# A change to a kernel

A Trainium2 kernel in raw Bass. Each change is traced through the code before it is run; then its result is given, and at the end why.

## The inputs

From the reference program:

~~~python
D_MODEL = 1024
BATCH = 1
SEQ = 256
DEPTH = 2
GRID_W = 64
CTX_LEN = 256
RET_HEADS = 4
RET_DK = 128
RET_DV = 256
RET_CHUNK = 128
RET_GAMMA_EXP0 = 5
NA_HEADS = 8
NA_DH = 64
NA_KH_MAX = 8
NA_KW = 16
FOU_GROUPS = 4
FOU_DG = 128
N_BRANCH = 3
D_FF = 2816
ROPE_BASE = 10000.0
LN_EPS = 1e-6
RET_QK_W = RET_HEADS * RET_DK
RET_V_W = RET_HEADS * RET_DV
NA_W = NA_HEADS * NA_DH
FOU_W = FOU_GROUPS * FOU_DG
SPLIT_SIZES = (RET_QK_W, RET_QK_W, RET_V_W, RET_V_W, NA_W, NA_W, NA_W, FOU_W, N_BRANCH * D_MODEL)
SPLIT_POINTS = tuple(sum(SPLIT_SIZES[:i + 1]) for i in range(len(SPLIT_SIZES) - 1))
D_IN = sum(SPLIT_SIZES)
DEEPNORM_ALPHA = (2 * DEPTH) ** 0.25
DEEPNORM_BETA = (8 * DEPTH) ** -0.25
kernel_name = 'hybrid_retention_natten_fnet_prefix_trunk'
~~~

The reference program's inputs, by name, type and shape:

~~~text
x: float32 [1, 256, 1024]
c: float32 [1, 1024]
ctx: float32 [1, 256, 1024]
c_ctx: float32 [1024]
ada_w: float32 [2, 1024, 9216]
ada_b: float32 [2, 9216]
ln_w: float32 [2, 3, 1024]
ln_b: float32 [2, 3, 1024]
ffa_w1: float32 [2, 1024, 2816]
ffa_w3: float32 [2, 1024, 2816]
ffa_w2: float32 [2, 2816, 1024]
mix_w_in: float32 [2, 1024, 8192]
ret_decay_logit: float32 [2, 2, 4]
ret_gn_w: float32 [2, 1024]
ret_gn_b: float32 [2, 1024]
ret_w_out: float32 [2, 1024, 1024]
na_rpb: float32 [2, 8, 15, 31]
na_w_out: float32 [2, 512, 1024]
fou_w_out: float32 [2, 512, 1024]
mix_w_o: float32 [2, 1024, 1024]
ffb_w1: float32 [2, 1024, 2816]
ffb_w3: float32 [2, 1024, 2816]
ffb_w2: float32 [2, 2816, 1024]
~~~

## The kernel

This version passes the check below. Parts that the changes do not touch are left out, as marked.

~~~python
import itertools
from contextlib import ExitStack
import concourse.bass as bass
from concourse import mybir
F32 = mybir.dt.float32
F32R = mybir.dt.float32r
ALU = mybir.AluOpType
ACT = mybir.ActivationFunctionType
AXX = mybir.AxisListType.X
P = 128
D = 1024
KD = D // P
SEQ = CTX = 256
TOK = SEQ + CTX
NT = TOK // P
LT = SEQ // P
DEPTH = 2
FF = 2816
KF = FF // P
GRID_W = 64
ROWS = SEQ // GRID_W
RH, DK, DV = 4, 128, 256
NH, DH = 8, 64
FG = 4
RPB_R, RPB_C = 15, 31
TAB = 128
EPS = 1e-6
ALPHA = float((2 * DEPTH) ** 0.25)
C_RQ, C_RK, C_RV, C_RG = 0, 512, 1024, 2048
C_NQ, C_NK, C_NV, C_FU, C_GT = 3072, 3584, 4096, 4608, 5120
RING = 4
TAIL = RING
UN = 1024
FFN_IT = KF // 2
SUBS = 3 * DEPTH
AR = 2
FFN_ADA = (2, 1, 1, 2, 1, 1, 0) * 3 + (0,)
N_FIRST = 2 * KD
N_FFN = FFN_IT * 4
def plan():
    at, u = {}, 0
    def put(name, n):
        nonlocal u
        at[name] = u
        u += n
    put("first", N_FIRST)
    for l in range(DEPTH):
        put(("w13", 3 * l), N_FFN)
        put(("w2", 3 * l), KF)
        put(("ret_in", l), 4 * 4)
        put(("rv", l), 8)
        put(("fu", l), 4)
        put(("na_in", l), 2 * 4)
        put(("nv", l), 4)
        put(("merge", l), 8 * 5)
        put(("wo", l), 8)
        put(("w13", 3 * l + 2), N_FFN)
        put(("w2", 3 * l + 2), KF)
    at["end"] = u
    return at
def trunk(nc, io, out):
    AT = plan()
    END = AT["end"]
    ctx = ExitStack()
    with ctx:
        def sem(name):
            return ctx.enter_context(nc.semaphore(name))
        def sb(name, shape, dt=F32, scope=ctx):
            return scope.enter_context(nc.sbuf_tensor(name, shape, dt))
        ps = ctx.enter_context(nc.psum_tensor("ps", [P, 8, 512], F32))
# ... lines 71 to 83 left out
        c2 = sb("c2", [P, 2, KD])
# ... lines 85 to 93 left out
        raw = sb("raw", [P, RING, UN])
# ... lines 95 to 102 left out
        def transition(scope):
            return (sb("lnw" + scope.tag, [P, D], scope=scope), sb("lnb" + scope.tag, [P, D], scope=scope),
                    sb("tA" + scope.tag, [P, 2, D], scope=scope), sb("tB" + scope.tag, [P, NT, D], scope=scope))
# ... lines 106 to 151 left out
        tab = nc.dram_tensor("rpb_table", [DEPTH, NH, RPB_R, TAB], F32).ap()
        loaded = [sem(f"loaded{i}") for i in range(RING)]
        w_rounded, w_split, unit_done = sem("w_rounded"), sem("w_split"), sem("unit_done")
        c_in, ident_in, const_in, pad_zero, pad_in, tab_in, dist_in, dft_in, adab_in = [
            sem(n) for n in ("c_in", "ident_in", "const_in", "pad_zero", "pad_in", "tab_in", "dist_in", "dft_in", "adab_in")]
        x_in, tables_set, c_sig, c_silu = [sem(n) for n in ("x_in", "tables_set", "c_sig", "c_silu")]
        lg_abs, lg_exp, lg_ready = sem("lg_abs"), sem("lg_exp"), sem("lg_ready")
        ada_loaded = [sem(f"ada_loaded{i}") for i in range(AR)]
        ada_step, adab_turned, adab_copied, adab_ready = [sem(n) for n in ("ada_step", "adab_turned", "adab_copied", "adab_ready")]
        gbias_in, first_mm, ada_mm, gate_ready, mods_ready = [sem(n) for n in ("gbias_in", "first_mm", "ada_mm", "gate_ready", "mods_ready")]
# ... lines 162 to 181 left out
        def tiles(i):
            return NT if i < SUBS - 2 else LT
        def htiles(i):
            return NT if i < SUBS - 1 else LT
        def post0(i):
            return sum(tiles(j) for j in range(i))
        def pre0(i):
            return sum(htiles(j) for j in range(i))
        def y0(i):
            return sum(tiles(j) - 1 for j in range(i))
        def width(i):
            return tiles(i) * P
        def mid(l):
            return TOK if l < DEPTH - 1 else SEQ
        ffns = [i for i in range(SUBS) if i % 3 != 1]
        def ff0(i):
            return KF * ffns.index(i)
        def stage0(i):
            return sum(KF if j % 3 != 1 else KD for j in range(i))
        IN_A = 28
        r_items = [[(h, s) for h in range(RH) for s in range(2 if l < DEPTH - 1 else 1)] for l in range(DEPTH)]
        n_items = [[(h, s, q) for h in range(NH) for s in range(2 if l < DEPTH - 1 else 1) for q in range(LT)]
                   for l in range(DEPTH)]
        f_items = [[(gr, s) for gr in range(FG) for s in range(2 if l < DEPTH - 1 else 1)] for l in range(DEPTH)]
        r0 = [0, len(r_items[0])]
        n0 = [0, len(n_items[0])]
        f0 = [0, len(f_items[0])]
        N_CONST = 10
        SCORE_BANKS = (0, 1, 6)
        def streams(i):
            return 2 if tiles(i) == NT else 1
        def early(l):
            return 2 // (len(r_items[l]) // RH)
        def key_n(item):
            return TOK if item[1] == 0 else CTX
        def chunks(i):
            return [(i, 2)] + ([(i + 1, 0), (i + 1, 1)] if i + 1 < SUBS else [])
        def ada0(i):
            return KD * sum(len(chunks(j)) for j in range(i))
        def gate_halves(i):
            return 2 * sum(streams(j) for j in range(i))
        def chunk_streams(s, w):
            return streams(s) if w == 2 else htiles(s) // LT
        def ada_sums(i):
            return gate_halves(i) + 2 * i
        MERGE_ADA = KD + 2
        ada_ops = list(itertools.accumulate((chunk_streams(s, w) for i in range(SUBS) for s, w in chunks(i) for _ in range(KD)),
                                            initial=0))
        def load_bias(queue, l, h):
            for r in range(ROWS):
                row = (l * NH + h) * RPB_R + 7 - r
                src = bass.AP(tab.tensor, offset=row * TAB, ap=[[1, GRID_W], [TAB, ROWS], [1, GRID_W]])
                part = (r % 2) * GRID_W
                queue.dma_start(bias[part:part + GRID_W, h % 2, r // 2, :].rearrange("p (r c) -> p r c", r=ROWS), src)\
                     .then_inc(bias_in[h % 2], 16)
        block = ctx.enter_context(nc.Block())
        @block.sync
        def _(sp):
            def unit(u, src):
                if u >= N_FIRST + RING:
                    sp.wait_ge(w_split, u - RING + 1)
                elif u >= RING:
                    sp.wait_ge(unit_done, u - RING + 1)
                s = u % RING
                k = src.shape[1]
                sp.dma_start(raw[:, s, :].rearrange("p (k n) -> p k n", k=k), src).then_inc(loaded[s], 16)
            def ada_load(i, n):
                s, w = chunks(i)[n // KD]
                kt, m = n % KD, ada0(i) + n
                if m >= AR:
                    sp.wait_ge(ada_step, ada_ops[m - AR + 1])
                sp.dma_start(araw[:, m % AR, :], io["ada_w"][s // 3, kt * P:(kt + 1) * P, bass.ds((s % 3 * 3 + w) * D, D)])\
                  .then_inc(ada_loaded[m % AR], 16)
            def gate_bias(i):
                if i:
                    sp.wait_ge(gate_ready, gate_halves(i))
                c = (i % 3 * 3 + 2) * D
                sp.dma_start(gbias[:], io["ada_b"][i // 3, c:c + D].partition_broadcast(P)).then_inc(gbias_in, 16)
            def rows(w, c0, n, k0=0, k1=KD):
                return w[k0 * P:k1 * P, bass.ds(c0, n)].rearrange("(k p) n -> p k n", p=P)
            sp.dma_start(c2[:, 0, :], io["c"].rearrange("a (k p) -> p (a k)", p=P), allow_slow_non_contiguous=True).then_inc(c_in, 16)
            sp.dma_start(c2[:, 1, :], io["c_ctx"].rearrange("(k p) -> p k", p=P), allow_slow_non_contiguous=True).then_inc(c_in, 16)
            for u in range(N_FIRST):
                unit(u, rows(io["ada_w"][0], u * P, P))
            def ln_params(i, T):
                lnw, lnb = T[0], T[1]
                if i % 3 == 1:
                    sp.wait_ge(unit_done, AT["wo", i // 3])
                elif i >= 1:
                    sp.wait_ge(ff_mul, 2 + ff0(i) + 1)
                sp.dma_start(lnw[:], io["ln_w"][i // 3, i % 3].partition_broadcast(P)).then_inc(ln_in, 16)
                sp.dma_start(lnb[:], io["ln_b"][i // 3, i % 3].partition_broadcast(P)).then_inc(ln_in, 16)
            def ffn(i):
                l, w = i // 3, "ffa" if i % 3 == 0 else "ffb"
                w1, w3, w2 = io[w + "_w1"][l], io[w + "_w3"][l], io[w + "_w2"][l]
                u = AT["w13", i]
                gate_bias(i)
                n_ada = KD * len(chunks(i))
                issued = 0
                for p in range(KF):
                    unit(u + 2 * p, rows(w1, p * P, P))
                    upto = min(n_ada, sum(FFN_ADA[:max(p - 4, 0)]) + AR)
                    for n in range(issued, upto):
                        ada_load(i, n)
                    issued = upto
                    unit(u + 2 * p + 1, rows(w3, p * P, P))
# ... lines 288 to 340 left out
            for t in range(LT):
                sp.wait_ge(x_ready, post0(SUBS - 1) + t + 1)
                sp.dma_start(out[0, t * P:(t + 1) * P, :], x[:, t, :]).then_inc(stored, 16)
            sp.wait_ge(stored, 16 * LT)
        @block.scalar
        def _(act):
            A = nc.scalar
            def rounded(u):
                if u >= END:
                    return
                s = u % RING
                act.wait_ge(loaded[s], 16 * (u // RING + 1))
                act.wait_ge(unit_done, u - RING + 1)
                A.activation(wh[:, s, :], raw[:, s, :], ACT.Copy).then_inc(w_rounded, 1)
            def norm(i, tB, u):
                def pre_scale(t):
                    act.wait_ge(pre_rstd, pre0(i) + t + 1)
                    A.activation(tB[:, t], x[:, t], ACT.Identity, scale=mv[:, 1, t, 2:3],
                                 bias=mv[:, 1, t, 3:4]).then_inc(pre_norm, 1)
                def modulate(t):
                    act.wait_ge(h_turned, pre0(i) + t + 1)
                    y = ps[:, 2 * t:2 * t + 2].rearrange("p a n -> p (a n)").rearrange("p (k n) -> p k n", k=KD)
                    s = t // LT
                    for k in range(KD):
                        ins = A.activation(tB[:, t, k * P:(k + 1) * P], y[:, k], ACT.Identity, scale=modT[:, i % 2, 1, k, s:s + 1],
                                           bias=modT[:, i % 2, 0, k, s:s + 1])
                    ins.then_inc(h_mod, 1)
                def round_h(t):
                    if t < NT - 1:
                        act.wait_ge(h_mod, (NT - 1) * i + t + 1)
                    else:
                        act.wait_ge(h_mod_last, i + 1)
                    A.activation(hh[:, :, t * P:(t + 1) * P], tB[:, t].rearrange("p (k n) -> p k n", k=KD),
                                 ACT.Copy).then_inc(h_hi, 1)
                n = htiles(i)
                if i == 0:
                    for t in range(n):
                        pre_scale(t)
                    for j in range(RING):
                        rounded(N_FIRST + j)
                else:
                    for t in range(LT):
                        pre_scale(t)
                        for j in range(2):
                            rounded(u + 2 * t + j)
                act.wait_ge(mods_ready, 2 * (i + 1))
                for t in range(LT):
                    modulate(t)
                    round_h(t)
                if i > 0:
                    for t in range(LT, n):
                        pre_scale(t)
                for t in range(LT, n):
                    if t < NT - 1:
                        modulate(t)
                    round_h(t)
            def form_b(i, u, src, n, ready, base, per):
                N = width(i)
                sh_ = (stage_m if i % 3 == 1 else stage_f)[0]
                for k0 in range(n):
                    if k0 >= TAIL:
                        rounded(u + RING + k0 - TAIL)
                    act.wait_ge(ready, base + per * (k0 + 1))
                    if k0 >= TAIL:
                        act.wait_ge(unit_done, u + k0 - TAIL + 1)
                    A.activation(sh_[:, k0 % TAIL, 0:N], src[:, k0, 0:N], ACT.Copy).then_inc(stage_hi, 1)
            def ffn(i):
                N = htiles(i) * P
                u, m = AT["w13", i], ff0(i)
                for p in range(KF):
                    v, j = u + 2 * p, p % 2
                    rounded(v + 4)
                    act.wait_ge(unit_done, v + 1)
                    act.wait_ge(ff_mul, m + p + 1)
                    A.activation(T_ffn[2][:, j, 0:N], ps[:, 2 * j, 0:N], ACT.Sigmoid).then_inc(ff_sig, 1)
                    rounded(v + 5)
                form_b(i, AT["w2", i], g, KF, ff_mul, 2 + m, 1)
            def decay(l, h):
                f, b = 2 * l * RH + h, (2 * l + 1) * RH + h
                act.wait_ge(dec_arg, RH * l + h + 1)
                if RH * l + h >= 1:
                    act.wait_ge(dec_ready, RH * l + h)
                A.activation(dec[:, h % 2, 0:2], dec[:, h % 2, 0:2], ACT.Exp)
                A.activation(dec2[:], dist[:, 2], ACT.Exp, scale=small[:, 5, f:f + 1])
                A.activation(dec[:, h % 2, 2:4], dist[:, 3], ACT.Exp, scale=small[:, 5, b:b + 1]).then_inc(dec_exp, 1)
            def retention(l):
                items, b = r_items[l], r0[l]
                per = len(items) // RH
                for h in range(1, early(l)):
                    decay(l, h)
                for t in range(len(items)):
                    act.wait_ge(r_out, b + t + 1)
                    if t >= 1:
                        act.wait_ge(r_var, b + t)
                    A.activation(rq2[:], ps[:, 4 + t % 3].rearrange("p (a n) -> p a n", a=2), ACT.Square).then_inc(r_sq, 1)
                    if t + 2 < len(items) and (t + 2) % per == 0 and (t + 2) // per >= early(l):
                        decay(l, (t + 2) // per)
# ... lines 438 to 461 left out
            def mixer(l):
                i, N = 3 * l + 1, mid(l)
                u = AT["ret_in", l]
                for j in range(16):
                    rounded(u + 4 + j)
                act.dma_start(dist[:], io["k_dist"]).then_inc(dist_in, 16)
                act.dma_start(dft_d[:], io["k_dft_d"]).then_inc(dft_in, 16)
                act.dma_start(dft_n[:], io["k_dft_n"]).then_inc(dft_in, 16)
                for p in range(4):
                    act.wait_ge(in_copied, 4 + IN_A * l + 2 * p + 2)
# ... lines 472 to 494 left out
                for t in range(NT):
                    act.wait_ge(*((nv_tile, (NT - 1) * l + t + 1) if t < NT - 1 else (unit_done, u + 4)))
                    A.copy(nv[:, t], ps[:, t]).then_inc(nv_copied, 1)
                attention(l, N)
# ... lines 499 to 501 left out
                def gate(v, mm, w):
                    act.wait_ge(unit_done, v + 2 * w + 1)
                    act.wait_ge(g_sum, 40 * l + 5 * mm + 2 * w + 1)
                    A.activation(sg[:, w, 0:N], ps[:, (0, 2, 5)[w], 0:N], ACT.Sigmoid).then_inc(g_sig, 1)
# ... lines 506 to 518 left out
            for t in range(LT):
                act.dma_start(x[:, t, :], io["x"][0, t * P:(t + 1) * P, :]).then_inc(x_in, 16)
                act.dma_start(x[:, LT + t, :], io["ctx"][0, t * P:(t + 1) * P, :]).then_inc(x_in, 16)
            act.wait_ge(c_in, 32)
            A.activation(c2s, c2[:], ACT.Sigmoid).then_inc(c_sig, 1)
            act.dma_start(ident[:], io["k_ident"]).then_inc(ident_in, 16)
            for l in range(DEPTH):
                act.dma_start(adarow[:, l, :], io["ada_b"][l].rearrange("(r c) -> r c", c=P)).then_inc(adab_in, 16)
            act.wait_ge(pad_zero, 1)
            for l in range(DEPTH):
                act.dma_start(pad[:, l, 48:48 + RPB_C], io["na_rpb"][l].rearrange("h r c -> (h r) c")).then_inc(pad_in, 16)
            norm(0, T_ffn[3], N_FIRST)
            for dst, name in ((flip, "k_flip"), (swap, "k_swap"), (ropeC, "k_rope_c"), (ropeS, "k_rope_s"), (wmask, "k_wmask")):
                act.dma_start(dst[:], io[name]).then_inc(const_in, 16)
            for l in range(DEPTH):
                act.dma_start(gnw[:, l, :], io["ret_gn_w"][l].rearrange("(k p) -> p k", p=P), allow_slow_non_contiguous=True).then_inc(const_in, 16)
                act.dma_start(gnb[:, l, :], io["ret_gn_b"][l].rearrange("(k p) -> p k", p=P), allow_slow_non_contiguous=True).then_inc(const_in, 16)
            act.dma_start(lgt[:], io["ret_decay_logit"].rearrange("l d h -> (l d h)").partition_broadcast(P)).then_inc(const_in, 16)
            act.wait_ge(pad_in, 16 * DEPTH)
            for l in range(DEPTH):
# ... lines 539 to 553 left out
        def _(pool):
            G = nc.gpsimd
            steps = [0]
            def link(ins):
                steps[0] += 1
                ins.then_inc(pool_step, 1)
                pool.wait_ge(pool_step, steps[0])
            def rstd(which, t, done):
                m = mv[:, which, t]
                link(G.tensor_scalar(m[:, 1:2], m[:, 1:2], EPS, None, ALU.add))
                ins = G.tensor_tensor(m[:, 2:3], m[:, 1:2], nhalf[:, 0:1], ALU.pow)
                if which == 0:
                    ins.then_inc(done, 1)
                    return
                link(ins)
                link(G.tensor_tensor(m[:, 3:4], m[:, 0:1], m[:, 2:3], ALU.mult))
                G.tensor_scalar(m[:, 3:4], m[:, 3:4], -1.0, None, ALU.mult).then_inc(done, 1)
            def norm(i, post, pre):
                npost, npre = tiles(i - 1) if post else 0, htiles(i) if pre else 0
                for t in range(max(npost, npre) + 1):
                    if t < npost:
                        pool.wait_ge(post_stat, post0(i - 1) + t + 1)
                        rstd(0, t, post_rstd)
                    if 1 <= t <= npre:
                        pool.wait_ge(pre_stat, pre0(i) + t)
                        rstd(1, t - 1, pre_rstd)
# ... lines 580 to 596 left out
        def _(dve):
            V = nc.vector
            steps = [0]
            def link(ins):
                steps[0] += 1
                ins.then_inc(dve_step, 1)
                dve.wait_ge(dve_step, steps[0])
            def f(ap):
                return ap.bitcast(F32)
            def split(u):
                if u >= END:
                    return
                dve.wait_ge(w_rounded, u + 1)
                s = u % RING
                V.tensor_tensor(wl[:, s, :], raw[:, s, :], f(wh[:, s, :]), ALU.subtract).then_inc(w_split, 1)
            def ada(i, n):
                s, w = chunks(i)[n // KD]
                kt, m = n % KD, ada0(i) + n
                dve.wait_ge(ada_loaded[m % AR], 16 * (m // AR + 1))
                for st in range(chunk_streams(s, w)):
                    c = c2[:, st, kt:kt + 1]
                    if kt == 0:
                        if m:
                            dve.wait_ge(ada_mm, ada_sums(i) + (0, gate_halves(i + 1) - gate_halves(i), gate_halves(i + 1) - gate_halves(i) + 1)[n // KD])
                        ins = V.tensor_scalar(acc[:, st], araw[:, m % AR], c, None, ALU.mult)
                    else:
                        dve.wait_ge(ada_step, ada_ops[m - 1] + st + 1)
                        ins = V.scalar_tensor_tensor(out=acc[:, st], in0=araw[:, m % AR], scalar=c, in1=acc[:, st], op0=ALU.mult, op1=ALU.add)
                    ins.then_inc(ada_step, 1)
            def take_gates(i, st, banks):
                dve.wait_ge(gbias_in, 16 * (i + 1))
                for h in range(2):
                    dve.wait_ge(ada_mm, ada_sums(i) + 2 * st + h + 1)
                    w = slice(h * 512, (h + 1) * 512)
                    V.scalar_tensor_tensor(out=gateB[:, st, w], in0=ps[:, banks[h], :], scalar=float(DV), in1=gbias[:, w], op0=ALU.mult,
                                           op1=ALU.add).then_inc(gate_ready, 1)
            def take_mods(s, w, bank, scale):
                ns = htiles(s) // LT
                c = s % 3 * 3 * KD + w * KD
                y = ps[:, bank, w * 2 * KD:(w + 1) * 2 * KD].rearrange("p (k s) -> p k s", k=KD)
                b = adaT[:, s // 3, c:c + KD].unsqueeze(2).broadcast_to([P, KD, ns])
                V.scalar_tensor_tensor(out=modT[:, s % 2, w, :, 0:ns], in0=y[:, :, 0:ns], scalar=scale, in1=b, op0=ALU.mult,
                                       op1=ALU.add).then_inc(mods_ready, 1)
            def next_mods(i, w, bank):
                dve.wait_ge(ada_mm, ada_sums(i + 1) - 1 + w)
                take_mods(i + 1, w, bank, float(DV))
            def norm(i, T, post, pre, y_done):
# ... lines 644 to 647 left out
                def stats(src, which, t, done):
                    for k in range(2):
                        ins = V.bn_stats(st[:, which, t % 2, 6 * k:6 * k + 6], src[:, k * 512:(k + 1) * 512])
                    link(ins)
                    V.bn_aggr(mv[:, which, t, 0:2], st[:, which, t % 2, 0:12]).then_inc(done, 1)
                def residual(t):
                    a = tA[:, t % 2]
                    if t < tiles(i - 1) - 1:
                        dve.wait_ge(y_tile, y0(i - 1) + t + 1)
                    else:
                        dve.wait_ge(unit_done, y_done)
                    dve.wait_ge(gate_ready, gate_halves(i))
                    link(V.scalar_tensor_tensor(out=a, in0=ps[:, 2 * t:2 * t + 2].rearrange("p a n -> p (a n)"),
                                                scalar=1.0 if (i - 1) % 3 == 1 else 0.5, in1=gateB[:, t // LT], op0=ALU.mult, op1=ALU.mult))
                    link(V.scalar_tensor_tensor(out=a, in0=x[:, t], scalar=ALPHA, in1=a, op0=ALU.mult, op1=ALU.add))
                    stats(a, 0, t, post_stat)
                def affine(t):
                    a = tA[:, t % 2]
                    dve.wait_ge(post_rstd, post0(i - 1) + t + 1)
                    link(V.scalar_tensor_tensor(out=a, in0=a, scalar=mv[:, 0, t, 0:1], in1=lnw[:], op0=ALU.subtract, op1=ALU.mult))
                    V.scalar_tensor_tensor(out=x[:, t], in0=a, scalar=mv[:, 0, t, 2:3], in1=lnb[:], op0=ALU.mult,
                                           op1=ALU.add).then_inc(x_ready, 1)
                    dve.wait_ge(x_ready, post0(i - 1) + t + 1)
                def rest(t):
                    dve.wait_ge(h_hi, pre0(i) + t + 1)
                    V.tensor_tensor(hl[:, :, t * P:(t + 1) * P], tB[:, t].rearrange("p (k n) -> p k n", k=KD),
                                    f(hh[:, :, t * P:(t + 1) * P]), ALU.subtract).then_inc(h_lo, 1)
                def modulate(t):
                    dve.wait_ge(h_turned, pre0(i) + t + 1)
                    dve.wait_ge(mods_ready, 2 * (i + 1))
                    y = ps[:, 2 * t:2 * t + 2].rearrange("p a n -> p (a n)").rearrange("p (k n) -> p k n", k=KD)
                    s = t // LT
                    for k in range(KD):
                        ins = V.tensor_scalar(tB[:, t, k * P:(k + 1) * P], y[:, k], modT[:, i % 2, 1, k, s:s + 1],
                                              modT[:, i % 2, 0, k, s:s + 1], ALU.mult, ALU.add)
                    ins.then_inc(h_mod_last, 1)
                def front(t):
                    if post:
                        affine(t)
                    if pre and t < npre:
                        stats(x[:, t], 1, t, pre_stat)
                if i == 0:
                    dve.wait_ge(x_in, 16 * NT)
                    for t in range(npre):
                        front(t)
                    dve.wait_ge(adab_turned, DEPTH)
                    V.tensor_copy(adaT[:].rearrange("p l r -> p (l r)"), ps[:, 6, 0:DEPTH * 72]).then_inc(adab_copied, 1)
                    dve.wait_ge(adab_copied, 1)
                    for l in range(DEPTH):
                        b = adaT[:, l].rearrange("p (s w k) -> p s w k", w=3, k=KD)[:, :, 1, :]
                        ins = V.tensor_scalar(b, b, 1.0, None, ALU.add)
                    link(ins)
                    for w in range(2):
                        dve.wait_ge(unit_done, (w + 1) * KD)
                        take_mods(0, w, 7 - 2 * w, 1.0)
                    for j in range(RING):
                        split(N_FIRST + j)
                    for t in range(LT):
                        rest(t)
                else:
                    u = y_done
                    residual(0)
                    residual(1)
                    front(0)
                    if npost > LT:
                        residual(2)
                    front(1)
                    if pre:
                        split(u)
                        split(u + 1)
                    if npost > LT:
                        residual(3)
                    if pre:
# ... lines 721 to 730 left out
            def form_b(i, u, src, n):
                N, b = width(i), stage0(i)
                sh_, sl_ = stage_m if i % 3 == 1 else stage_f
                for k0 in range(n):
                    if k0 >= TAIL:
                        split(u + RING + k0 - TAIL)
                    dve.wait_ge(stage_hi, b + k0 + 1)
                    V.tensor_tensor(sl_[:, k0 % TAIL, 0:N], src[:, k0, 0:N], f(sh_[:, k0 % TAIL, 0:N]), ALU.subtract).then_inc(stage_lo, 1)
            def ffn(i):
                N = htiles(i) * P
                u, m = AT["w13", i], ff0(i)
                n_ada, n = KD * len(chunks(i)), 0
                for p in range(KF):
# ... lines 744 to 749 left out
                    dve.wait_ge(ff_gate, m + p + 1)
                    dve.wait_ge(unit_done, v + 2)
                    V.tensor_tensor(g[:, p, 0:N], sgb, ps[:, 2 * j + 1, 0:N], ALU.mult).then_inc(ff_mul, 1)
                    if p == 7:
# ... lines 754 to 764 left out
            def rope(l, k):
                t = kq[:, k, 0:SEQ]
                dve.wait_ge(rope_mm, 8 * l + k + 1)
                V.tensor_tensor(rq2[:, k % 2], ps[:, 5 + k % 2, 0:SEQ], ropeS[:], ALU.mult)
                link(V.tensor_tensor(t, t, ropeC[:], ALU.mult))
                V.tensor_tensor(t, t, rq2[:, k % 2], ALU.add).then_inc(rope_done, 1)
            def dec_first(l, h):
                ff_, bb = 2 * l * RH + h, (2 * l + 1) * RH + h
                d = dec[:, h % 2, 0:2]
                link(V.tensor_scalar(d, dist[:, 0], small[:, 5, ff_:ff_ + 1], None, ALU.mult))
                V.scalar_tensor_tensor(out=d, in0=dist[:, 1], scalar=small[:, 5, bb:bb + 1], in1=d, op0=ALU.mult,
                                       op1=ALU.add).then_inc(dec_arg, 1)
            def decays(l):
                dve.wait_ge(dist_in, 16 * (l + 1))
                for h in range(early(l)):
                    dec_first(l, h)
# ... lines 781 to 796 left out
                def variance(t):
                    dve.wait_ge(r_var, b + t + 1)
                    V.tensor_scalar(rve[:, t % 2], ps[:, 7, SEQ:SEQ + LT], EPS, None, ALU.add).then_inc(r_vare, 1)
                def diagonal(t):
                    dve.wait_ge(r_rstd, b + t + 1)
                    for q in range(LT):
                        ins = V.tensor_scalar(rr[:, t % 2, q], ident[:], rve[:, t % 2, q:q + 1], float(DV), ALU.mult, ALU.mult)
                    ins.then_inc(r_diag, 1)
                def scale(t):
                    dve.wait_ge(r_spread, b + t + 1)
                    V.tensor_copy(rsp[:], ps[:, 7, 0:SEQ]).then_inc(r_taken, 1)
                    dve.wait_ge(r_taken, b + t + 1)
                    dve.wait_ge(r_sq, b + t + 1)
                    for a in range(2):
                        ins = V.tensor_tensor(ro[:, a], ps[:, 4 + t % 3, a * SEQ:(a + 1) * SEQ], rsp[:], ALU.mult)
                    ins.then_inc(r_used, 1)
                    dve.wait_ge(r_used, b + t + 1)
                def finish(t):
                    h, s = items[t]
                    for a in range(2):
                        k = 2 * h + a
                        ins = V.tensor_scalar(ro[:, a], ro[:, a], gnw[:, l, k:k + 1], gnb[:, l, k:k + 1], ALU.mult, ALU.add)
                    link(ins)
                    w = rgz[:, 2 * h:2 * h + 2, s * SEQ:(s + 1) * SEQ]
                    V.tensor_tensor(w, w, ro[:], ALU.mult).then_inc(r_fin, 1)
# ... lines 822 to 840 left out
                def invert(t):
                    dve.wait_ge(n_exp, b + t + 1)
                    if t >= 3:
                        dve.wait_ge(n_turn, b + t - 2)
                    link(V.reciprocal(nmax[:, t % 3, 3:4], nmax[:, t % 3, 2:3]))
                    V.tensor_scalar(jd[:, t % 3], flip[:] if items[t][1] == 0 else ident[:], nmax[:, t % 3, 3:4], None,
                                    ALU.mult).then_inc(n_jd, 1)
                def maximum(t):
                    h, s, q = items[t]
                    y = ps[:, SCORE_BANKS[t % 3]]
                    dve.wait_ge(n_score, b + t + 1)
                    if s == 0:
                        if q == 0:
                            dve.wait_ge(bias_masked, NH * l + h + 1)
                        link(V.tensor_tensor(y[:, 0:SEQ], y[:, 0:SEQ], bias[:, h % 2, q], ALU.add))
                    link(V.tensor_reduce(nmax[:, t % 3, 0:1], y[:, 0:key_n(items[t])], AXX, ALU.max))
                    V.tensor_scalar(nmax[:, t % 3, 1:2], nmax[:, t % 3, 0:1], -1.0, None, ALU.mult).then_inc(n_max, 1)
# ... lines 858 to 868 left out
            def copy_in(dst, u, idx):
                dve.wait_ge(unit_done, u + 1)
                V.tensor_copy(dst, ps[:, idx % 4, 0:dst.shape[-1]]).then_inc(in_copied, 1)
            def mixer(l):
# ... lines 873 to 891 left out
                for t in range(NT):
                    if t < NT - 1:
                        dve.wait_ge(rv_tile, (NT - 1) * l + t + 1)
                    else:
                        dve.wait_ge(unit_done, u + KD)
                    y = ps[:, 2 * t:2 * t + 2].rearrange("p a n -> p (a n)").rearrange("p (h n) -> p h n", h=RH)
                    m = vmean[:, t % 2]
                    link(V.tensor_reduce(m, y, AXX, ALU.add))
                    link(V.tensor_scalar(m, m, 1.0 / DV, None, ALU.mult))
                    V.tensor_tensor(rv[:, t].rearrange("p (h n) -> p h n", h=RH), y,
                                    m.unsqueeze(2).broadcast_to([P, RH, DV]), ALU.subtract).then_inc(rv_copied, 1)
                retention(l)
                for j in range(4):
# ... lines 905 to 922 left out
                for j in range(4):
                    split(u + 4 + j + 4)
                    dve.wait_ge(unit_done, u + 4 + j + 1)
                    d = nkq[:, 1, j]
                    ins = V.tensor_scalar(d[:, 0:SEQ].rearrange("p (r c) -> p r c", c=GRID_W)[:, :, ::-1],
# ... lines 928 to 943 left out
                for mm in range(KD):
                    v, q = u + 5 * mm, 5 + 40 * l + 5 * mm
                    z = rgz[:, mm, 0:N]
                    def gated(w, out, bank, uu):
                        dve.wait_ge(g_sig, 3 + 24 * l + 3 * mm + w + 1)
                        dve.wait_ge(unit_done, v + uu)
                        V.tensor_tensor(out, sg[:, w, 0:N], ps[:, bank, 0:N], ALU.mult).then_inc(g_sum, 1)
                    split(v + 4)
# ... lines 952 to 958 left out
                        gated(w, sg[:, w, 0:N], bank, 4)
                        dve.wait_ge(g_sum, q + 2 + 2 * n)
                        V.tensor_tensor(z, z, sg[:, w, 0:N], ALU.add).then_inc(g_sum, 1)
                        dve.wait_ge(g_sum, q + 3 + 2 * n)
                    if mm == 3:
                        next_mods(i, 0, 6)
                    if mm == 7:
                        next_mods(i, 1, 7)
                    else:
                        for n in range(2):
                            ada(i, MERGE_ADA + 2 * mm + n)
                form_b(i, AT["wo", l], rgz, KD)
            dve.sem_inc(ff_mul, 2)
            dve.sem_inc(in_copied, 4)
            dve.sem_inc(g_sum, 5)
            dve.sem_inc(w_split, N_FIRST)
            dve.wait_ge(c_sig, 1)
            V.tensor_tensor(c2[:], c2[:], c2s, ALU.mult).then_inc(c_silu, 1)
            norm(0, T_ffn, False, True, 0)
            dve.wait_ge(lg_exp, 1)
            link(V.tensor_scalar(small[:, 2], small[:, 1], 2.0, None, ALU.add))
            link(V.reciprocal(small[:, 3], small[:, 2]))
            link(V.tensor_tensor(small[:, 2], small[:, 1], small[:, 3], ALU.mult))
            link(V.tensor_tensor(small[:, 3], small[:, 2], small[:, 2], ALU.mult))
            link(V.tensor_scalar(small[:, 4], small[:, 3], 1.0 / 15, None, ALU.mult))
            for c in (13, 11, 9, 7, 5, 3):
                link(V.scalar_tensor_tensor(out=small[:, 4], in0=small[:, 4], scalar=1.0 / c, in1=small[:, 3],
                                            op0=ALU.add, op1=ALU.mult))
            link(V.tensor_scalar(small[:, 4], small[:, 4], 1.0, -2.0, ALU.add, ALU.mult))
            link(V.tensor_tensor(small[:, 4], small[:, 4], small[:, 2], ALU.mult))
            V.scalar_tensor_tensor(out=small[:, 5], in0=lgt[:], scalar=0.0, in1=small[:, 4], op0=ALU.min,
                                   op1=ALU.add).then_inc(lg_ready, 1)
            dve.wait_ge(lg_ready, 1)
            for l in range(DEPTH):
                ffn(3 * l)
                norm(3 * l + 1, T_ffn, True, True, AT["ret_in", l])
                mixer(l)
                norm(3 * l + 2, T_mix, True, True, AT["w13", 3 * l + 2])
                ffn(3 * l + 2)
                norm(3 * l + 3, T_ffn, True, 3 * l + 3 < SUBS, AT["w13", 3 * l + 3] if 3 * l + 3 < SUBS else END)
        @block.tensor
        def _(pe):
            T = nc.tensor
            def three(out, a, b, start, stop):
                T.matmul(out, a[0], b[0], start=start, stop=False)
                T.matmul(out, a[0], b[1], start=False, stop=False)
                return T.matmul(out, a[1], b[0], start=False, stop=stop)
            def ready(u):
                pe.wait_ge(w_split, u + 1)
            def form_a(u, bank, src, n, kts=KD, row=0, last=True, n0=0):
                s = u % RING
                if row == 0:
                    ready(u)
                for kt in range(kts):
                    c = (row + kt) * P
                    ins = three(ps[:, bank, n0:n], (wh[:, s, c:c + P], wl[:, s, c:c + P]),
                                (src[0][:, kt, n0:n], src[1][:, kt, n0:n]), kt == 0, kt == kts - 1)
                if last:
                    ins.then_inc(unit_done, 1)
            def first(u):
                s, w, k = u % RING, u // KD, u % KD
                pe.wait_ge(loaded[s], 16 * (u // RING + 1))
                c = 2 * (w * KD + k)
                for kt in range(KD):
                    ins = T.matmul(ps[:, 7 - 2 * w, c:c + 2], raw[:, s, kt * P:(kt + 1) * P], c2[:, :, kt], start=kt == 0, stop=kt == KD - 1)
                ins.then_inc(unit_done, 1)
            def ada_gates(i, st, banks):
                pe.wait_ge(ada_step, ada_ops[ada0(i) + KD])
                for h in range(2):
                    T.matmul(ps[:, banks[h], :], mean256[:], acc[:, st, h * 512:(h + 1) * 512], start=True, stop=True).then_inc(ada_mm, 1)
            def ada_mods(i, w, bank):
                pe.wait_ge(ada_step, ada_ops[ada0(i) + (w + 2) * KD])
                for k in range(KD):
                    for st in range(htiles(i + 1) // LT):
                        c = 2 * (w * KD + k) + st
                        ins = T.matmul(ps[:, bank, c:c + 1], acc[:, st, k * P:(k + 1) * P], mean256[:, 0:1], start=True, stop=True)
                ins.then_inc(ada_mm, 1)
            def turn(i, t):
                tB = (T_mix if i % 3 == 2 else T_ffn)[3]
                pe.wait_ge(pre_norm, pre0(i) + t + 1)
                for k in range(KD):
                    ins = T.transpose(ps[:, 2 * t + k // 4, (k % 4) * P:(k % 4 + 1) * P], tB[:, t, k * P:(k + 1) * P], ident[:])
                ins.then_inc(h_turned, 1)
            def begin(i, units):
                if i:
                    turn(i, 0)
                    turn(i, 1)
                pe.wait_ge(h_lo, pre0(i) + LT)
                if htiles(i) == LT:
                    for u, bank in units:
# ... lines 1049 to 1058 left out
            def form_b(i, u, n, made, count):
                b = stage0(i)
                sh_, sl_ = stage_m if i % 3 == 1 else stage_f
                def product(k0, t, first=False, last=False):
                    s = (u + k0) % RING
                    a = (sh_[:, k0 % TAIL, t * P:(t + 1) * P], sl_[:, k0 % TAIL, t * P:(t + 1) * P])
                    for h in range(2):
                        w = slice(h * 512, (h + 1) * 512)
                        ins = three(ps[:, 2 * t + h, :], a, (wh[:, s, w], wl[:, s, w]), first, last)
                    return ins
                def staged(k0):
                    pe.wait_ge(w_split, u + k0 + 1)
                    pe.wait_ge(stage_lo, b + k0 + 1)
                staged(0)
                late = (0, 1) if i % 3 != 1 else (2, 3)
                for t in [t for t in range(tiles(i)) if t not in late] + [t for t in range(tiles(i)) if t in late]:
                    if t == late[0]:
                        pe.wait_ge(made, count)
                    ins = product(0, t, first=True)
                ins.then_inc(unit_done, 1)
                for k0 in range(1, n - TAIL):
                    staged(k0)
                    for t in range(tiles(i)):
                        ins = product(k0, t)
                    ins.then_inc(unit_done, 1)
                for t in range(tiles(i)):
                    for k0 in range(n - TAIL, n):
# ... lines 1086 to 1088 left out
                        if t == tiles(i) - 1:
                            ins.then_inc(unit_done, 1)
                        elif k0 == n - 1:
                            ins.then_inc(y_tile, 1)
            def ffn(i):
# ... lines 1094 to 1096 left out
                for p in range(KF):
# ... lines 1098 to 1105 left out
                    if i + 1 < SUBS and p == 13:
                        pe.wait_ge(gate_ready, gate_halves(i + 1))
                        ada_mods(i, 0, 4)
                    if i + 1 < SUBS and p == 20:
                        ada_mods(i, 1, 5)
                pe.wait_ge(gate_ready, gate_halves(i + 1))
                if i + 1 < SUBS:
                    pe.wait_ge(mods_ready, 2 * (i + 2))
                form_b(i, AT["w2", i], KF, ff_mul, 2 + m + KF)
            def token_form(u, n, width_, tile_done, between={}):
                kt_per = UN // width_
                def product(k, t):
                    s = (u + k) % RING
                    for kk in range(kt_per):
                        kt = k * kt_per + kk
                        a = (hh[:, kt, t * P:(t + 1) * P], hl[:, kt, t * P:(t + 1) * P])
                        for h in range(width_ // 512):
                            w = slice(kk * 512 + h * 512, kk * 512 + (h + 1) * 512)
                            ins = three(ps[:, t * (width_ // 512) + h, :], a, (wh[:, s, w], wl[:, s, w]),
                                        kt == 0, kt == KD - 1)
                    return ins
                for k in range(n - TAIL):
                    ready(u + k)
                    for t in range(NT):
                        ins = product(k, t)
                    ins.then_inc(unit_done, 1)
                for t in range(NT):
                    for k in range(n - TAIL, n):
# ... lines 1134 to 1136 left out
                        if t == NT - 1:
                            ins.then_inc(unit_done, 1)
                        elif k == n - 1:
                            ins.then_inc(tile_done, 1)
# ... lines 1141 to 1144 left out
                def scores(t):
                    h, s = items[t]
                    if t >= 2:
                        pe.wait_ge(r_prob, b + t - 1)
                    for j, kt in enumerate(range(NT) if s == 0 else range(LT, NT)):
                        ins = T.matmul(ps[:, 2 * (t % 2) + j // 2, (j % 2) * SEQ:(j % 2 + 1) * SEQ],
                                       kq[:, h, kt * P:(kt + 1) * P], kq[:, 4 + h, s * SEQ:(s + 1) * SEQ],
                                       start=True, stop=True)
                    ins.then_inc(r_score, 1)
                def values(t):
                    h, s = items[t]
                    pe.wait_ge(r_prob, b + t + 1)
                    if t >= 3:
                        pe.wait_ge(r_used, b + t - 2)
                    kts = list(range(NT) if s == 0 else range(LT, NT))
                    for a in range(2):
                        for j, kt in enumerate(kts):
                            c = h * DV + a * P
                            ins = T.matmul(ps[:, 4 + t % 3, a * SEQ:(a + 1) * SEQ], rv[:, kt, c:c + P], rp[:, t % 2, j],
                                           start=j == 0, stop=j == len(kts) - 1)
                    ins.then_inc(r_out, 1)
                def variance(t):
                    pe.wait_ge(r_sq, b + t + 1)
                    if t >= 1:
                        pe.wait_ge(r_taken, b + t)
                    for q in range(LT):
                        for a in range(2):
                            ins = T.matmul(ps[:, 7, SEQ + q:SEQ + q + 1], rq2[:, a, q * P:(q + 1) * P], mean256[:, 0:1],
                                           start=a == 0, stop=a == 1)
                    ins.then_inc(r_var, 1)
                def spread(t):
                    pe.wait_ge(r_diag, b + t + 1)
                    T.matmul(ps[:, 7, 0:SEQ], mean256[:], rr[:, t % 2].rearrange("p q n -> p (q n)"), start=True, stop=True)\
                     .then_inc(r_spread, 1)
# ... lines 1179 to 1197 left out
                def scores(t):
                    h, s, q = items[t]
                    if t >= 3:
                        pe.wait_ge(n_exp, b + t - 2)
                    p0 = DH * (h % 2)
                    c = s * SEQ + q * P
                    T.matmul(ps[:, SCORE_BANKS[t % 3], 0:key_n(items[t])], nkq[p0:p0 + DH, 1, h // 2, c:c + P],
                             nkq[p0:p0 + DH, 0, h // 2, s * SEQ:TOK], start=True, stop=True).then_inc(n_score, 1)
                def turned(t):
                    pe.wait_ge(n_jd, b + t + 1)
                    if t >= 2:
                        pe.wait_ge(n_turnc, b + t - 1)
                    for j in range(key_n(items[t]) // P):
                        w = slice(j * P, (j + 1) * P)
                        ins = T.matmul(ps[:, 2 + t % 2, w], prob[:, t % 3, w], jd[:, t % 3], start=True, stop=True)
                    ins.then_inc(n_turn, 1)
                def values(t):
                    h, s, q = items[t]
                    pr = h // 2
                    pe.wait_ge(n_turnc, b + t + 1)
                    if t % (2 * per) == 0 and pr >= 2:
                        pe.wait_ge(n_lo, 4 * l + pr - 1)
                    p0, c = DH * (h % 2), s * SEQ + q * P
                    kts = list(range(NT) if s == 0 else range(LT, NT))
                    for j, kt in enumerate(kts):
                        ins = T.matmul(ps[p0:p0 + DH, 4 + pr % 2, c:c + P], nv[:, kt, h * DH:(h + 1) * DH],
                                       probT[:, t % 2, j * P:(j + 1) * P], start=j == 0, stop=j == len(kts) - 1)
                    ins.then_inc(n_out, 1)
# ... lines 1226 to 1232 left out
            def mixer(l):
                i, N, src = 3 * l + 1, mid(l), (hh, hl)
                c0 = IN_A * l + 1
                def inputs(u, idx, n, fresh=True):
                    for j in range(4):
                        if j or fresh:
                            pe.wait_ge(in_copied, c0 + idx + j)
                            form_a(u + j, j, src, n)
                        if KD < idx + j < 2 * KD:
                            rope(idx + j - KD - 1)
                def rope(k):
                    pe.wait_ge(in_copied, c0 + 3 + KD + k + 1)
                    if k >= 2:
                        pe.wait_ge(rope_done, 8 * l + k - 1)
                    T.matmul(ps[:, 5 + k % 2, 0:SEQ], swap[:], kq[:, k, 0:SEQ], start=True, stop=True).then_inc(rope_mm, 1)
# ... lines 1248 to 1295 left out
                pe.wait_ge(nv_copied, NT * (l + 1))
                pe.wait_ge(gate_ready, gate_halves(i + 1))
                attention(l)
                u = AT["merge", l]
# ... lines 1300 to 1315 left out
                        pe.wait_ge(n_lo, 4 * (l + 1))
                    form_a(v + 3, 3, (ah, al), N, kts=4, last=False)
                    form_a(v + 3, 4, (fh, fl), N, kts=4, row=4)
                    pe.wait_ge(g_sig, sgn + 3)
                    form_a(v + 4, 5, src, N)
                pe.wait_ge(mods_ready, 2 * (i + 2))
                form_b(i, AT["wo", l], KD, g_sum, 5 + 40 * (l + 1))
            pe.wait_ge(c_silu, 1)
            for u in range(RING):
                first(u)
            pe.wait_ge(ident_in, 16)
            pe.wait_ge(adab_in, 16 * DEPTH)
            for l in range(DEPTH):
                T.transpose(ps[:, 6, l * 72:(l + 1) * 72], adarow[:, l, :], ident[0:72, 0:72]).then_inc(adab_turned, 1)
            for u in range(RING, N_FIRST):
                first(u)
            turn(0, 0)
            turn(0, 1)
            pe.wait_ge(mods_ready, 2)
            pe.wait_ge(adab_copied, 1)
            turn(0, 2)
            turn(0, 3)
            for l in range(DEPTH):
                ffn(3 * l)
                mixer(l)
                ffn(3 * l + 2)
def constants():
    import numpy as np
    f32 = np.float32
    k = {"k_ident": np.eye(P, dtype=f32)}
    flip = np.zeros((P, P), f32)
    for r in range(P // GRID_W):
        for c in range(GRID_W):
            flip[r * GRID_W + GRID_W - 1 - c, r * GRID_W + c] = 1
    k["k_flip"] = flip
    swap = np.zeros((P, P), f32)
    C, S = np.zeros((P, SEQ), f32), np.zeros((P, SEQ), f32)
# ... lines 1353 to 1383 left out
_INS = ['x', 'c', 'ctx', 'c_ctx', 'ada_w', 'ada_b', 'ln_w', 'ln_b', 'ffa_w1', 'ffa_w3', 'ffa_w2', 'mix_w_in',
        'ret_decay_logit', 'ret_gn_w', 'ret_gn_b', 'ret_w_out', 'na_rpb', 'mix_w_o',
        'ffb_w1', 'ffb_w3', 'ffb_w2']
def kernel(**inputs):
# ... lines 1388 to 1391 left out
    arrays, io = {}, {}
    both = [("na_fou_w_out", np.concatenate([inputs["na_w_out"], inputs["fou_w_out"]], axis=1))]
    for name, a in [(n, inputs[n]) for n in _INS] + both + list(constants().items()):
        a = np.ascontiguousarray(a)
        arrays[f"in_{name}"] = a
        io[name] = nc.dram_tensor(f"in_{name}", a.shape, mybir.dt.from_np(a.dtype), kind="ExternalInput").ap()
    out = nc.dram_tensor("out_0", (1, SEQ, D), F32, kind="ExternalOutput").ap()
# ... lines 1399 to 1402 left out
~~~

## The check

Each version is built for the chip and then run in the instruction-level simulator with its race detector on. The run must end, and the outputs must be finite and agree with the reference within bounds. A version can fail by a data race, a semaphore race, a deadlock, NaN or inf, wrong values, a read of memory that it has not written, or a refusal by the build. The simulator fills memory that was never written with NaN and refuses most reads of bytes that still belong to an earlier tile. The race detector takes semaphore waits and drains, with what follows from them, as order. Queue order serves between TensorE's matmuls and transposes, except in the row-tile case below; on another engine it does not order a compute instruction's write after an earlier compute instruction's read, whatever the distance. It also counts as data races, when nothing orders them, two engines on one PSUM bank and 32-partition quadrant, reads included; two matmuls from different row tiles of one tiling mode into one bank and quadrant; and two Pool instructions in which different Q7 cores both read or both write the same 16 partitions, the cores being counted from each operand's start partition. A wait on an engine's compute instruction covers its earlier compute instructions. Most reads of SBUF or PSUM bytes last written under another tensor's name are refused, padding included.

## Change 1, to the kernel above

~~~diff
--- before.py
+++ after.py
@@ -35,7 +35,7 @@
 SUBS = 3 * DEPTH
 AR = 2
 FFN_ADA = (2, 1, 1, 2, 1, 1, 0) * 3 + (0,)
-N_FIRST = 2 * KD
+N_FIRST = KD
 N_FFN = FFN_IT * 4
 def plan():
     at, u = {}, 0
@@ -215,17 +215,19 @@
         def key_n(item):
             return TOK if item[1] == 0 else CTX
         def chunks(i):
+            if i < 0:
+                return [(0, 0)]
             return [(i, 2)] + ([(i + 1, 0), (i + 1, 1)] if i + 1 < SUBS else [])
         def ada0(i):
-            return KD * sum(len(chunks(j)) for j in range(i))
+            return KD * sum(len(chunks(j)) for j in range(-1, i))
         def gate_halves(i):
             return 2 * sum(streams(j) for j in range(i))
         def chunk_streams(s, w):
             return streams(s) if w == 2 else htiles(s) // LT
         def ada_sums(i):
-            return gate_halves(i) + 2 * i
+            return 1 + gate_halves(i) + 2 * i
         MERGE_ADA = KD + 2
-        ada_ops = list(itertools.accumulate((chunk_streams(s, w) for i in range(SUBS) for s, w in chunks(i) for _ in range(KD)),
+        ada_ops = list(itertools.accumulate((chunk_streams(s, w) for i in range(-1, SUBS) for s, w in chunks(i) for _ in range(KD)),
                                             initial=0))
         def load_bias(queue, l, h):
             for r in range(ROWS):
@@ -262,7 +264,8 @@
             sp.dma_start(c2[:, 0, :], io["c"].rearrange("a (k p) -> p (a k)", p=P), allow_slow_non_contiguous=True).then_inc(c_in, 16)
             sp.dma_start(c2[:, 1, :], io["c_ctx"].rearrange("(k p) -> p k", p=P), allow_slow_non_contiguous=True).then_inc(c_in, 16)
             for u in range(N_FIRST):
-                unit(u, rows(io["ada_w"][0], u * P, P))
+                ada_load(-1, u)
+                unit(u, rows(io["ada_w"][0], D + u * P, P))
             def ln_params(i, T):
                 lnw, lnb = T[0], T[1]
                 if i % 3 == 1:
@@ -687,9 +690,13 @@
                     if pre and t < npre:
                         stats(x[:, t], 1, t, pre_stat)
                 if i == 0:
+                    ada(-1, 0)
                     dve.wait_ge(x_in, 16 * NT)
                     for t in range(npre):
                         front(t)
+                        ada(-1, 1 + t)
+                    for n in range(1 + npre, KD):
+                        ada(-1, n)
                     dve.wait_ge(adab_turned, DEPTH)
                     V.tensor_copy(adaT[:].rearrange("p l r -> p (l r)"), ps[:, 6, 0:DEPTH * 72]).then_inc(adab_copied, 1)
                     dve.wait_ge(adab_copied, 1)
@@ -697,9 +704,10 @@
                         b = adaT[:, l].rearrange("p (s w k) -> p s w k", w=3, k=KD)[:, :, 1, :]
                         ins = V.tensor_scalar(b, b, 1.0, None, ALU.add)
                     link(ins)
-                    for w in range(2):
-                        dve.wait_ge(unit_done, (w + 1) * KD)
-                        take_mods(0, w, 7 - 2 * w, 1.0)
+                    dve.wait_ge(unit_done, N_FIRST)
+                    take_mods(0, 1, 5, 1.0)
+                    dve.wait_ge(ada_mm, 1)
+                    take_mods(0, 0, 7, float(DV))
                     for j in range(RING):
                         split(N_FIRST + j)
                     for t in range(LT):
@@ -1016,11 +1024,11 @@
                 if last:
                     ins.then_inc(unit_done, 1)
             def first(u):
-                s, w, k = u % RING, u // KD, u % KD
+                s = u % RING
                 pe.wait_ge(loaded[s], 16 * (u // RING + 1))
-                c = 2 * (w * KD + k)
+                c = 2 * (KD + u)
                 for kt in range(KD):
-                    ins = T.matmul(ps[:, 7 - 2 * w, c:c + 2], raw[:, s, kt * P:(kt + 1) * P], c2[:, :, kt], start=kt == 0, stop=kt == KD - 1)
+                    ins = T.matmul(ps[:, 5, c:c + 2], raw[:, s, kt * P:(kt + 1) * P], c2[:, :, kt], start=kt == 0, stop=kt == KD - 1)
                 ins.then_inc(unit_done, 1)
             def ada_gates(i, st, banks):
                 pe.wait_ge(ada_step, ada_ops[ada0(i) + KD])
@@ -1331,6 +1339,7 @@
                 first(u)
             turn(0, 0)
             turn(0, 1)
+            ada_mods(-1, 0, 7)
             pe.wait_ge(mods_ready, 2)
             pe.wait_ge(adab_copied, 1)
             turn(0, 2)
~~~

### Trace

1. The hunks in order.
- `N_FIRST` goes from 16 to 8. It shifts every unit index in `plan()`, the `unit` waits, and `dve.sem_inc(w_split, N_FIRST)`.
- `chunks(-1)` becomes `[(0, 0)]`. `ada0` and `ada_ops` gain a leading group of 8 row tiles, and `ada_sums` gains 1.
- SP: each first unit is preceded by `ada_load(-1, u)` into `araw` slot u % 2 with `ada_loaded[u % 2]`. The units now read columns from D.
- DVE `norm(0)`: `ada(-1, 0..7)` on `acc`, `araw`, `c2` and `ada_step`.
- DVE: `take_mods(0, 1, 5, 1.0)` comes after `unit_done` 8, then `take_mods(0, 0, 7, float(DV))` after `ada_mm` 1.
- PE `first`: only bank 5, columns 2*(8+u).
- PE: `ada_mods(-1, 0, 7)` goes between `turn(0, 1)` and the wait on `mods_ready` 2.

2. `N_FIRST`. For u = 4..11 SP waits on `unit_done` u-3. At u = 12 it waits `w_split >= 9`. The pre-increment of 8 plus the split of unit 8 gives 9, and unit 8 held slot 0, which unit 12 reuses. `rounded(8)` waits for `loaded[0] >= 48` and `unit_done >= 5`. Slot 0 has received units 0, 4 and 8, so 48 is right, and unit 4 has been consumed. The ring numbering stays consistent.

3. Index tables. `ada0(-1)` sums over `range(-1, -1)` and is 0. `ada0(0)` is 8 and `ada0(1)` is 32. `chunk_streams(0, 0)` is `htiles(0) // LT` = 4 // 2 = 2. So `ada_ops[1]` = 2 and `ada_ops[8]` = 16. The next eight entries belong to chunk (0, 2) with `streams(0)` = 2, so `ada_ops[16]` = 32. `ada_sums(0)` is 1, which matches one `ada_mm` increment from the new call.

4. Loads. m = 0 and m = 1 issue without waiting. m = 2 waits `ada_step >= ada_ops[1]` = 2, that is, both streams of row tile 0, which frees `araw` slot 0. m = 7 waits for `ada_ops[6]` = 12. The source columns are `bass.ds((0 * 3 + 0) * D, D)`, the shift chunk, while the units cover D to 2D, the scale chunk. Does SP block the units that PE needs? Unit 2 sits behind `ada_load(-1, 2)`, which needs only DVE's first two ops, and these need only `ada_loaded[0]` and `c2`. No cycle arises here.

5. DVE start. The order on the queue is:
- `V.tensor_tensor(c2[:], c2[:], c2s, ALU.mult).then_inc(c_silu, 1)`
- `norm(0, T_ffn, False, True, 0)`, whose first printed action is `ada(-1, 0)`
- in it `dve.wait_ge(ada_loaded[m % AR], 16 * (m // AR + 1))`, with m = 0 this is `ada_loaded[0] >= 16`
- `V.tensor_scalar(acc[:, st], araw[:, m % AR], c, None, ALU.mult)` with `c = c2[:, st, kt:kt + 1]`.

The scalar pointer reads the bytes that the immediately preceding DVE instruction writes. Does any wait order them? `c_silu` is waited on only by PE in the printed code. `ada_loaded[0]` comes from `ada_load(-1, 0)`, and for m = 0 SP skips its `ada_step` wait. SP's earlier instructions are the two `c2` loads and nothing from DVE. So the wait carries no knowledge that the multiply has finished. With kt = 0 and m = 0 the `ada_mm` wait is skipped too.

6. Could queue order serve? The Trainium skill's VectorE page says the DRAIN does not make a same-engine read-after-write safe, and names a per-partition scalar operand read by the next op as read stale when no semaphore stands between. The rest of the code joins such pairs with `link` or a self-wait, for example `dve.wait_ge(adab_copied, 1)` after the `adaT` copy. Before this change, the first DVE read of `c2` came in `ffn(0)`, behind many `link` waits that cover the multiply. The early call loses that cover. Four lines at the top of DVE's `norm` are left out; the verdict rests on the printed lines. This is an unordered write and read of `c2`.

7. Later `ada(-1, n)`. For kt >= 1 the wait is `ada_step >= ada_ops[n - 1] + st + 1`. At n = 1, st = 0 it is 1, and at n = 7, st = 1 it is 12 + 2 = 14, the own stream's previous op. Those waits also cover the `c2` multiply. The last op brings `ada_step` to 16. Only stream 0 of row tile 0 is certainly uncovered, and stream 1 follows it with no wait either.

8. PE `ada_mods(-1, 0, 7)`. The unchanged line is `pe.wait_ge(ada_step, ada_ops[ada0(i) + (w + 2) * KD])`. With i = -1 and w = 0 the index is 0 + 16, so the wait is for `ada_ops[16]` = 32. Who brings `ada_step` to 32? After `ada(-1, 7)` it stands at 16. The next `ada` calls are in `ffn(0)` on DVE, after `norm(0)`. Inside `norm(0)` DVE stands at `dve.wait_ge(ada_mm, 1)`, whose increment comes from this very `ada_mods`. PE waits for 32, DVE waits for PE, and ACT waits for `mods_ready` 2. That is a cycle on every schedule, reached after the layer norm statistics and the bias turn.

9. PSUM of the new path. `first` writes columns 16..31 of bank 5, and `take_mods` with w = 1 reads columns 16..31 there after all eight units are done. `ada_mods` would write columns 0..15 of bank 7, apart from the transposes in bank 6. `turn(0, 2)` in banks 4-5 and `turn(0, 3)` in banks 6-7 come after `mods_ready` 2. `turn(0, 0)` and `turn(0, 1)` use banks 0-3. No bank conflict shows. The scale `float(DV)` undoes the 1/256 of `mean256`, and fp32 operands are legal for these engines.

10. Weighing. Two faults stand. The cycle of step 8 is certain but needs DVE to pass its whole statistics section first. The `c2` access of step 5 lies at the start of DVE's queue, between neighbouring instructions, with no wait on any path, so the detector meets it before anything blocks. The forecast is a data race on `c2` first; should it not be counted, the run ends in the deadlock.

Verdict before the run: it fails with a data race (chance of passing: 2 in 100).

### Result

The version failed with a data race.

~~~text
RaceCondition: Single-core race (core 0)
READ(c2) without proper synchronization with prior op WRITE(c2) which is DVE instruction #1, but this READ is only synchronized with DVE instructions through #0.
Prior Instruction I-4387 : DVE TensorTensor wait:S[c_sig]>=1 out=[dt.float32@c2_set:[[16, 128], [1, 16]]] in=[dt.float32@c2_set:[[16, 128], [1, 16]], dt.float32@nms_set:[[16, 128], [1, 16]]] op=AluOpType.mult  update:S[c_silu]++1
Current Instruction I-4389 : DVE TensorScalarPtr wait:S[ada_loaded0]>=16 out=[dt.float32@acc_set:[[2048, 128], [1, 1024]]] in=[dt.float32@araw_set:[[2048, 128], [1, 1024]], dt.float32@c2_set:[[16, 128], [1, 1]]] op0=AluOpType.mult reverse0=False op1=AluOpType.bypass reverse1=False apply_transpose=False is_tensor_scalar_addr=False is_scalar_tensor_tensor=False is_tensor_tensor_scan=False negate_second_output=False  update:S[ada_step]++1
~~~

## Trying a fix

Step 5 found this race: DVE instruction #1 writes `c2`, and the TensorScalarPtr behind `ada_loaded0` >= 16 reads it. A DVE wait on `c_silu` must order the pair. Step 8's cycle also needs mending: `ada_mods(-1, 0, 7)` must wait for 16, not 32.

~~~diff
--- before.py
+++ after.py
@@ -983,4 +983,5 @@
             dve.wait_ge(c_sig, 1)
             V.tensor_tensor(c2[:], c2[:], c2s, ALU.mult).then_inc(c_silu, 1)
+            dve.wait_ge(c_silu, 1)
             norm(0, T_ffn, False, True, 0)
             dve.wait_ge(lg_exp, 1)
@@ -1036,5 +1037,5 @@
                     T.matmul(ps[:, banks[h], :], mean256[:], acc[:, st, h * 512:(h + 1) * 512], start=True, stop=True).then_inc(ada_mm, 1)
             def ada_mods(i, w, bank):
-                pe.wait_ge(ada_step, ada_ops[ada0(i) + (w + 2) * KD])
+                pe.wait_ge(ada_step, ada_ops[ada0(i) + (w + (1 if i < 0 else 2)) * KD])
                 for k in range(KD):
                     for st in range(htiles(i + 1) // LT):
~~~

The self-wait completes the `c2` product before either stream reads it. PE now waits for `ada_ops[8]` = 16, reached by `ada(-1, 7)`, so `ada_mm` 1 arrives; later calls keep their counts. SP's loads m = 8 and 9 need 14 and 16, both reached. The risk is in left-out lines: an increment of `w_rounded` not tied to `N_FIRST`, where `mean256` is set, and whether `acc` or `araw` shares bytes with start-up data. Passing is likely. Chance of passing: 82 in 100.

The patched version passed the check.

The pass shows that the two edits together satisfy the check; no run tested either alone, and the patched version was not run on a chip. The self-wait cures the fault with the one order that the read needs, and the new index ends the cycle of step 8. The early shift-chunk path stays whole; DVE only gives up starting `ada(-1, 0)` before the product is finished. The left-out lines named as risks brought no failure in this run.

## Why change 1 failed

The rule comes from the message and the check's text: on DVE only waits and drains order a read after a write. In the passing kernel the `link` self-waits of `norm(0)` stood between the multiply and `ffn(0)`. The Trainium skill's VectorE page measured stale per-partition scalars on trn2 without a semaphore between two consecutive DVE ops, so a chip can be harmed if the `araw` load has already landed.

The trace in hindsight. The forecast was right. Step 5 decided it and step 6 gave the chip rule.

Step 7 is false in "Only stream 0 of row tile 0 is certainly uncovered": both kt = 0 reads, st = 0 and st = 1, lack a wait for the multiply.

Step 8's cycle holds on recount, though the failing run stopped earlier and did not show it. The patched version lacks it, since its index (0 + 1) * 8 gives `ada_ops[8]` = 16.

The opening of `norm` was left out, a doubt the message settles. Step 6's first read in `ffn(0)`, step 8's next `ada` calls and step 9's 1/256 in `mean256` rested on left-out lines.

To carry over. When a helper call is moved to an earlier place on the same Vector queue, list what it reads, per-partition scalars included, and find the wait or drain that covers each writer there. A wait on a DMA that does not depend on the writer gives no such cover.
